# A change to a kernel

A Trainium2 kernel in raw Bass. Each change is traced through the code before it is run; then its result is given, and at the end why.

## The inputs

From the reference program:

~~~python
D_MODEL = 2048
BATCH = 1
SEQ = 512
DEPTH = 1
CHUNK = 64
HEAD_DIM = 128
SWA_Q_HEADS = 8
SWA_KV_HEADS = 2
SWA_GROUP = SWA_Q_HEADS // SWA_KV_HEADS
WINDOW = 128
WINDOW_CHUNKS = WINDOW // CHUNK
FOX_HEADS = 8
Q_BLOCK = 128
ROPE_THETA = 10000.0
D_FF = ((8 * D_MODEL // 3 + 255) // 256) * 256
EPS = 1e-6
NEG_INF = -1e30
SWA_Q_W = SWA_Q_HEADS * HEAD_DIM
SWA_KV_W = SWA_KV_HEADS * HEAD_DIM
FOX_W = FOX_HEADS * HEAD_DIM
IN_WIDTHS = (SWA_Q_W, SWA_KV_W, SWA_KV_W, FOX_W, FOX_W, FOX_W, FOX_HEADS, D_MODEL, D_MODEL)
IN_TOTAL = sum(IN_WIDTHS)
kernel_name = 'hybrid_swa_sink_fox_swiglu_adaln_block'
_drawn_inputs = setup_inputs
def setup_inputs(seed: int = 0) -> dict:
    key = jax.random.key(seed)
    ks = jax.random.split(key, 20)
    L, D = DEPTH, D_MODEL
    def nrm(k, shape, scale):
        return jax.random.normal(k, shape, jnp.float32) * scale
    return {
        'x': nrm(ks[0], (BATCH, SEQ, D), 1.0),
        'c': nrm(ks[1], (BATCH, D), 1.0),
        'w_ada': nrm(ks[2], (L, D, 6 * D), 0.5 * D ** -0.5),
        'b_ada': nrm(ks[3], (L, 6 * D), 0.01),
        'norm1_w': 1.0 + nrm(ks[4], (L, D), 0.02),
        'w_in': nrm(ks[5], (L, D, IN_TOTAL), D ** -0.5),
        'b_forget': 1.0 + nrm(ks[6], (L, FOX_HEADS), 0.5),
        'swa_q_norm_w': 1.0 + nrm(ks[7], (L, HEAD_DIM), 0.02),
        'swa_k_norm_w': 1.0 + nrm(ks[8], (L, HEAD_DIM), 0.02),
        'swa_sinks': nrm(ks[9], (L, SWA_Q_HEADS), 0.5),
        'fox_q_norm_w': 1.0 + nrm(ks[10], (L, HEAD_DIM), 0.02),
        'fox_k_norm_w': 1.0 + nrm(ks[11], (L, HEAD_DIM), 0.02),
        'w_o_swa': nrm(ks[12], (L, SWA_Q_W, D), SWA_Q_W ** -0.5),
        'w_o_fox': nrm(ks[13], (L, FOX_W, D), FOX_W ** -0.5),
        'w_out': nrm(ks[14], (L, D, D), D ** -0.5),
        'norm2_w': 1.0 + nrm(ks[15], (L, D), 0.02),
        'w_ffn_in': nrm(ks[16], (L, D, 2 * D_FF), D ** -0.5),
        'w_ffn_out': nrm(ks[17], (L, D_FF, D), D_FF ** -0.5),
    }
def setup_inputs(seed=0):
    import zlib
    import numpy as np
    out = dict(_drawn_inputs(seed))
    spreads = {}
    factors = {'b_ada': 5.848,
     'norm1_w': 8.0,
     'swa_q_norm_w': 8.0,
     'swa_k_norm_w': 8.0,
     'swa_sinks': 8.0,
     'fox_q_norm_w': 8.0,
     'fox_k_norm_w': 8.0,
     'norm2_w': 8.0}
    for name, (base, spread) in spreads.items():
        noise = np.random.default_rng([zlib.crc32(name.encode()), seed]).standard_normal(out[name].shape)
        drawn = base * np.exp(spread * noise) if base else spread * noise
        out[name] = __import__('jax').numpy.asarray(drawn.astype(out[name].dtype))
    for name, factor in factors.items():
        out[name] = (out[name] * factor).astype(out[name].dtype)
    return out
~~~

## The kernel

This version passes the check below. Parts that the changes do not touch are left out, as marked.

~~~python
from contextlib import ExitStack
import numpy as np
import concourse.bass as bass
from concourse import mybir
P = 128
ALU = mybir.AluOpType
ACT = mybir.ActivationFunctionType
F32 = mybir.dt.float32
F32R = mybir.dt.float32r
D = 2048
S = 512
TB = S // P
KD = D // P
DH = 128
HQ = 8
# ... lines 16 to 32 left out
UN = 2 * P
RING = 4
LEAD = 3
GK = 2
G_N = KD // GK
# ... lines 38 to 44 left out
ADA0_STEPS = 2 * D // UN
# ... lines 46 to 76 left out
def shape_constants():
# ... lines 78 to 80 left out
    cos, sin = np.cos(ang).T.astype(np.float32), np.sin(ang).T.astype(np.float32)
# ... lines 82 to 89 left out
def build_block(nc, x, c, w_ada, b_ada, norm1_w, w_in, b_forget, swa_q_norm_w, swa_k_norm_w,
                swa_sinks, fox_q_norm_w, fox_k_norm_w, w_o_swa, w_o_fox, w_out, norm2_w,
                w_ffn_in, w_ffn_out, consts, out):
    with ExitStack() as ctx:
        def sem(name):
            return ctx.enter_context(nc.semaphore(name))
        T = 4 * S
        arena_base = (nc.sbuf_base + 31) // 32 * 32
        arena_bytes = nc.sbuf_usable_end - arena_base
        def at(name, offset, cols, dt=F32):
            assert offset + 4 * cols <= arena_bytes, (name, offset, cols)
            return nc.alloc_sbuf_tensor_at(name, [P, cols], dt, offset=arena_base + offset)
        H = 0
        STORE = H + 2 * KD * T
        RAW = STORE + 36 * T
# ... lines 105 to 108 left out
        TAB = FORGET + 2 * T
        WORK = TAB + 2 * T
        h_hi = at("h_hi", H, KD * S, F32R)
        h_lo = at("h_lo", H + KD * T, KD * S, F32R)
        w_raw = at("w_raw", RAW, RING * UK * UN)
        w_hi = at("w_hi", WHI, RING * UK * UN, F32R)
# ... lines 115 to 121 stand in the diff
        val = at("val", STORE + 10 * T, 10 * S)
        qf = at("qf", STORE + 20 * T, 8 * S)
        kf = at("kf", STORE + 28 * T, 8 * S)
        of_hi = at("of_hi", STORE + 20 * T, 8 * S, F32R)
        of_lo = at("of_lo", STORE + 28 * T, 8 * S, F32R)
        oa_hi = at("oa_hi", STORE + 2 * T, 8 * S, F32R)
        oa_lo = at("oa_lo", STORE + 12 * T, 8 * S, F32R)
        x2 = at("x2", STORE + 8 * T, KD * S)
        r2 = at("r2", STORE + 35 * T, S)
        mov = at("mov", H, PAIRS * 2 * CW, F32R)
        blocks_of = [at("blocks0", STORE + 24 * T, 8 * HB), at("blocks1", STORE + 28 * T, 8 * HB)]
        ht = at("ht", STORE + 32 * T, 2 * S)
        u_stage = at("u_stage", STORE + 28 * T, 2 * CW, F32R)
        y_grp = [at("y_grp0", STORE + 28 * T, 4 * S), at("y_grp1", STORE + 32 * T, 4 * S)]
        out_st = at("out_st", H + 42 * T, 2 * TB * S)
        w_sum = [at("w_sum0", WHI + 14 * T, 4 * HB), at("w_sum1", FORGET + 7 * T, 4 * HB)]
        w_slot = [at("w_slot0", WHI, 2 * CW, F32R), at("w_slot1", WHI + 7 * T, 2 * CW, F32R),
                  at("w_slot2", FORGET, 2 * CW, F32R)]
        xr = at("xr", STORE + 24 * T, 4 * S)
        sq2 = at("sq2", STORE + 28 * T, 2 * S)
        sumsq = at("sumsq", STORE + 30 * T, S)
        small_all = at("small_all", SMALL, (FORGET - SMALL) // 4)
        small, o = {}, 0
        for name, cols in (("ident", P), ("ones", P), ("mod", 6 * KD), ("bada", 6 * KD), ("vec", 64),
# ... lines 146 to 152 stand in the diff
        ident, ones, mod, bada, vec = (small[n] for n in ("ident", "ones", "mod", "bada", "vec"))
# ... lines 154 to 160 stand in the diff
        sin = at("sin", TAB + T, S)
        foxmask = at("foxmask", TAB, S)
        swamask = at("swamask", TAB + T, 2 * P)
        ada_acc = at("ada_acc", WORK, 4 * UN)
        ramp_acc = [at("ramp_acc0", WORK, 4 * UN), at("ramp_acc1", TAB, 4 * UN)]
# ... lines 166 to 170 left out
        rs = at("rs", W4 + 2 * T, 2 * S)
        vecrows = at("vecrows", W4, 2 * P)
        diag = at("diag", W4 + 2 * T, S)
        fl_raw = at("fl_raw", W4 + 3 * T, KD * HQ)
        fl_hi = at("fl_hi", W4 + 3 * T + 4 * KD * HQ, KD * HQ, F32R)
        fl_lo = at("fl_lo", W4 + 3 * T + 8 * KD * HQ, KD * HQ, F32R)
        BW = TAB + T + 8 * P
# ... lines 178 to 182 left out
        fq_head = at("fq_head", BW + 40 * P + T, S, F32R)
        q_swa = at("q_swa", BW + 80 * P + T, S)
        gates = at("gates", W4, 4 * S)
        fz = at("fz", FORGET, 2 * S)
        bank = [ctx.enter_context(nc.psum_tensor(f"bank{b}", [P, S], F32)) for b in range(8)]
# ... lines 188 to 193 left out
        ada_mac, ada_summed, ada_cols = sem("ada_mac"), sem("ada_summed"), sem("ada_cols")
        col_copied, mod_ready, scale_ready = sem("col_copied"), sem("mod_ready"), sem("scale_ready")
        const_landed, vec_landed = sem("const_landed"), sem("vec_landed")
        x_landed = [sem(f"x_landed{t}") for t in range(TB)]
# ... lines 198 to 201 left out
        g_landed = [sem("g_landed0"), sem("g_landed1")]
        x_squared, r_root, r_ready, diag_ready = (
            sem("x_squared"), sem("r_root"), sem("r_ready"), sem("diag_ready"))
        x_turned, xt_copied, x_spilled, xn_ready = (
            sem("x_turned"), sem("xt_copied"), sem("x_spilled"), sem("xn_ready"))
# ... lines 207 to 219 stand in the diff
        p_scaled, p_turned, pt_act, pt_dve, v_copied, pv_done, o_hi_done, o_ready = (
            sem("p_scaled"), sem("p_turned"), sem("pt_act"), sem("pt_dve"), sem("v_copied"),
            sem("pv_done"), sem("o_hi_done"), sem("o_ready"))
        gate_spilled, gates_landed = sem("gate_spilled"), sem("gates_landed")
        m_step, m_hi_done, m_ready = sem("m_step"), sem("m_hi_done"), sem("m_ready")
# ... lines 225 to 248 left out
        def tile(t, n, width=S):
            if isinstance(n, int):
                return t[:, n * width:(n + 1) * width]
            return t[:, bass.ds(n * width, width)]
        def col(t, n, k=1):
            return t[:, n:n + k] if isinstance(n, int) else t[:, bass.ds(n, k)]
# ... lines 255 to 260 left out
        after = {id(a): b for a, b in zip((ph_a, ph_b, ph_c), (ph_b, ph_c, ph_d))}
# ... lines 262 to 279 left out
        def y_rotate(eng, y):
# ... lines 281 to 284 left out
            eng.tensor_tensor(hd, tile(rot, y), hd, ALU.mult).then_inc(y_chain, 1)
            eng.wait_ge(y_chain, n + 2)
            eng.tensor_tensor(tmp[0:half], hd[half:DH], sin[half:DH, :], ALU.mult).then_inc(y_chain, 1)
            eng.tensor_tensor(tmp[half:DH], hd[0:half], sin[0:half, :], ALU.mult).then_inc(y_chain, 1)
            eng.wait_ge(y_chain, n + 4)
            eng.tensor_tensor(hd, hd, cos[:], ALU.mult).then_inc(y_chain, 1)
            eng.wait_ge(y_chain, n + 5)
            dst = tile(rot, y) if isinstance(y, int) else rot[:, bass.ds((y - 1) * S + S, S)]
            eng.tensor_tensor(dst, hd, tmp, ALU.add).then_inc(y_chain, 1)
# ... lines 294 to 322 left out
        fox_at = [(4 + qb, 0) for qb in range(TB)]
# ... lines 324 to 328 left out
        def _(sp):
            sp.dma_start(ident[:], consts[:, 0:P]).then_inc(const_landed, 16)
            def load_x(tb):
                sp.dma_start(x_rows[:, tb * D:(tb + 1) * D], x_tb[tb]).then_inc(x_landed[tb], 16)
            def load(u, src, width=UN):
                dst = unit(w_raw, u).rearrange("p (k n) -> p k n", k=UK)
                sp.dma_start(dst[:, :, 0:width], src).then_inc(raw_landed[u % RING], 32)
            def load_pair(u, kq, col0, col1):
                dst = unit(w_raw, u).rearrange("p (k n) -> p k n", k=UK)
                for t, c0 in enumerate((col0, col1)):
                    sp.dma_start(dst[:, :, t * P:(t + 1) * P],
                                 w_in_k[:, kq * UK:(kq + 1) * UK, bass.ds(c0, P)]).then_inc(raw_landed[u % RING], 16)
            def load_ada(u, kq, c0):
                load(u, w_ada_k[:, kq * UK:(kq + 1) * UK, bass.ds(c0, UN)])
            def split(r):
                sp.wait_ge(lo_done, r + 1)
            def summed(a):
                sp.wait_ge(ada_mac, UK * (a + 1))
            def load_first(p):
                k0 = p * GK
                sp.dma_start(g_raw[:, (p % 2) * GK * 4 * P:(p % 2 + 1) * GK * 4 * P].rearrange("p (k n) -> p k n", k=GK),
                             w_in_k[:, k0:k0 + GK, KA0:KA0 + 4 * P]).then_inc(g_landed[p % 2], 16)
            def load_quarter(p, j):
                for b, c0, landed, n in ((j * UK, D, raw_landed, 32), (shift_block(j), 0, shift_landed, 16)):
                    sp.dma_start(ramp_w[:, b * UN:(b + UK) * UN].rearrange("p (k n) -> p k n", k=UK),
                                 w_ada_k[:, j * UK:(j + 1) * UK, c0 + p * UN:c0 + (p + 1) * UN]).then_inc(landed[j], n)
            load_quarter(0, 0)
            sp.wait_ge(vec_zeroed, 1)
            rows = [(c, 0), (norm1_w, KD), (norm2_w, 2 * KD)]
            for v, r0 in rows:
                sp.dma_start(vecrows[r0:r0 + KD, 0:P], v.rearrange("a (r p) -> (a r) p", p=P)).then_inc(vec_landed, 16)
            for n, w in enumerate((swa_q_norm_w, swa_k_norm_w, fox_q_norm_w, fox_k_norm_w)):
                sp.dma_start(vecrows[3 * KD + n:3 * KD + n + 1, 0:P], w).then_inc(vec_landed, 16)
            sp.dma_start(vecrows[0:6 * KD, P:2 * P], b_ada.rearrange("a (r p) -> (a r) p", p=P)).then_inc(vec_landed, 16)
            load_x(0)
            load_quarter(0, 1)
            load_x(1)
            load_quarter(0, 2)
            load_x(2)
# ... lines 368 to 374 stand in the diff
                    summed(2 * (STEP * (p - 1) + j) + 1)
                    load_quarter(p, j)
                    if j == 1:
# ... lines 378 to 384 stand in the diff
            sp.dma_start(sinks[:], swa_sinks.to_broadcast([P, HQ])).then_inc(tab_landed, 16)
            sp.dma_start(bf[0:HQ, :], b_forget.rearrange("a h -> h a")).then_inc(tab_landed, 16)
            with sp.Fori(0, A_I) as i:
                for j in range(A_N):
                    split(A_R + A_N * i + j - 2)
# ... lines 390 to 397 left out
            with sp.Fori(0, B_I) as i:
                for j in range(B_N):
                    split(B_R + B_N * i + j - RING)
                    load(B_U + j, w_in_k[:, (j % 4) * UK:(j % 4 + 1) * UK, bass.ds(G0 + (j // 4) * D + i * UN, UN)])
            split(C_R - 1)
            with sp.Fori(0, C_I) as i:
# ... lines 404 to 409 left out
            with sp.Fori(0, D_I) as i:
# ... lines 411 to 417 left out
            for v, (part, g, s, steps, p, ch, n) in enumerate(UNITS):
                if v >= RING:
                    sp.wait_ge(lo_p, v - RING + 1)
                    sp.wait_ge(sums_done, 3 * (v - RING + 1))
                dst = e_raw_slot(v).rearrange("p (k n) -> p k n", k=2)
                if part == 1:
                    for half, c0 in enumerate((DFF + g * HB, g * HB)):
                        sp.dma_start(dst[:, :, half * HB:(half + 1) * HB],
                                     w_fi_k[:, 2 * p:2 * p + 2, c0:c0 + HB]).then_inc(e_raw[v % RING], 16)
                else:
                    sp.dma_start(dst, w_fo_k[:, 2 * p:2 * p + 2, n * 2 * HB:(n + 1) * 2 * HB]
                                 ).then_inc(e_raw[v % RING], 16)
            for m in range(OG * TB):
                n, tb = divmod(m, TB)
                sp.wait_ge(o_copied, m + 1)
                sp.dma_start(out_tb[tb][:, n * S:(n + 1) * S],
                             tile(out_st, (n % 2) * TB + tb)).then_inc(out_stored[n % 2], 16)
            for q in range(2):
                sp.wait_ge(out_stored[q], 16 * TB * OG // 2)
        @block.tensor
        def _(pe):
            def gemm(r, slot, hi, lo, k0, banks, first, last, ready=None, reads=None, ks=range(UK)):
# ... lines 440 to 442 left out
                for k in ks:
                    if ready is not None:
                        pe.wait_ge(ready, reads(k0 + k))
                    for t, b in enumerate(banks):
# ... lines 447 to 451 left out
                        mm = nc.tensor.matmul(bank[b][:], lhsT=wlo[:, cols], rhs=xh, start=False, stop=last_k)
                if ks[-1] == UK - 1:
                    mm.then_inc(unit_done, 1)
            def cols_of_step(s):
                pe.wait_ge(ada_summed, s + 3)
                pe.wait_ge(col_copied, s + 1)
                for t in range(2):
                    mm = nc.tensor.matmul(bank[4][:, t:t + 1], lhsT=ada_sum[:, t * P:(t + 1) * P],
                                          rhs=ones[:, 0:1], start=True, stop=True)
                mm.then_inc(ada_cols, 1)
            pe.wait_ge(const_landed, 16)
            pe.wait_ge(ones_set, 1)
            pe.wait_ge(vec_landed, 16 * 8)
            nc.tensor.transpose(bank[5][:, 0:P], vecrows[:, 0:P], ident[:])
# ... lines 466 to 478 stand in the diff
                for t in range(2):
                    k = 2 * p + t
                    for tb in range(TB):
                        mm = nc.tensor.matmul(bank[2 + t][:, tb * P:(tb + 1) * P],
                                              lhsT=x_rows[:, tb * D + k * P:tb * D + (k + 1) * P],
                                              rhs=diag[:, tb * P:(tb + 1) * P], start=True, stop=True)
# ... lines 485 to 491 stand in the diff
                                              lhsT=ramp_acc[p % 2][:, n * 2 * UN + t * P:n * 2 * UN + (t + 1) * P],
                                              rhs=ones[:, 0:1], start=n == 0, stop=n == 1)
                mm.then_inc(ada_cols, 2)
            def first_unit(p, kk):
                if kk == 0:
                    pe.wait_ge(lo_done, p + 1)
                k = GK * p + kk
                pe.wait_ge(h_ready, k + 3)
                whi, wlo = unit(w_hi, p % 2), unit(w_lo, p % 2)
                xh, xl = tile(h_hi, k), tile(h_lo, k)
                for t, b in ((0, 6), (2, 7), (None, 5), (1, 0), (3, 1)):
                    if t is None:
                        wh, wl, dst = fl_hi[:, k * HQ:(k + 1) * HQ], fl_lo[:, k * HQ:(k + 1) * HQ], bank[b][0:HQ, :]
                    else:
                        cols = slice((kk * 4 + t) * P, (kk * 4 + t + 1) * P)
                        wh, wl, dst = whi[:, cols], wlo[:, cols], bank[b][:]
                    nc.tensor.matmul(dst, lhsT=wh, rhs=xh, start=k == 0, stop=False)
                    nc.tensor.matmul(dst, lhsT=wh, rhs=xl, start=False, stop=False)
                    mm = nc.tensor.matmul(dst, lhsT=wl, rhs=xh, start=False, stop=k == KD - 1)
                    if t == 2 and k == KD - 1:
                        mm.then_inc(y0_done, 1)
                if kk == GK - 1:
                    mm.then_inc(unit_done, 1)
# ... lines 515 to 530 stand in the diff
                    pe.wait_ge(first_evicted, 1)
                else:
                    pe.wait_ge(act_evicted, evicted)
                    pe.wait_ge(first_evicted, 2)
                pe.wait_ge(y_stats, y + 1)
                nc.tensor.matmul(bank[6][:], lhsT=ones[:], rhs=tile(sq, 0), start=True, stop=True)
                for tb in range(TB):
                    mm = nc.tensor.transpose(bank[7][:, tb * P:(tb + 1) * P],
                                             sq[:, S + tb * P:S + (tb + 1) * P], ident[:])
                mm.then_inc(y_posts, 1)
            y_post(0, None)
            with pe.Fori(0, A_I) as i:
                for j in range(A_N):
                    if j == 0:
                        pe.wait_ge(act_evicted, 2 * i + 2)
                    if j == 4:
                        pe.wait_ge(act_evicted, 2 * i + 3)
                        pe.wait_ge(first_evicted, 2)
# ... lines 549 to 554 left out
                    if j == 4:
                        pe.wait_ge(act_evicted, 2 * i + 4)
                        pe.wait_ge(first_evicted, 3)
                        pe.wait_ge(col_copied, ADA_A + 2 * i + 2)
                        for t in range(2):
                            mm = nc.tensor.matmul(bank[4 + t][:], lhsT=ones[:], rhs=tile(sq, t),
                                                  start=True, stop=True)
                        mm.then_inc(x_posts, 1)
# ... lines 563 to 566 left out
            def probabilities(where, n):
                pe.wait_ge(p_scaled, n)
                for b, (bk, cb) in enumerate(where):
                    mm = nc.tensor.transpose(bank[bk][:, cb * P:(cb + 1) * P], logits[:, b * P:(b + 1) * P], ident[:])
                mm.then_inc(p_turned, 1)
            def weighted_values(blocks, n):
# ... lines 573 to 576 left out
                for qb, b0 in enumerate(starts(blocks)):
                    for m, kb in enumerate(blocks[qb]):
                        mm = nc.tensor.matmul(bank[4][:, qb * P:(qb + 1) * P], lhsT=v_head[:, kb * P:(kb + 1) * P],
                                              rhs=pt[:, (b0 + m) * P:(b0 + m + 1) * P],
                                              start=m == 0, stop=m == len(blocks[qb]) - 1)
                mm.then_inc(pv_done, 1)
            with pe.Fori(0, B_I) as h:
                for j in range(B_N):
# ... lines 585 to 590 left out
                    if j == 0:
# ... lines 592 to 594 left out
                        pe.wait_ge(y_stats, KVH + HQ + 1)
                        pe.wait_ge(col_copied, ADA_C + 1)
                        for qb in range(TB):
# ... lines 598 to 600 left out
                            mm = nc.tensor.matmul(bank[4 + qb][:, 0:n], lhsT=fq_head[:, qb * P:(qb + 1) * P],
                                                  rhs=fk_rows[:, 0:n], start=False, stop=True)
                        mm.then_inc(s_done, 1)
                    if j == 2:
                        probabilities(fox_pt, 2 * h + 1)
                    if j == 3:
                        weighted_values(fox_blocks, 2 * h + 1)
                        pe.wait_ge(q_copied, 2 * h + 2)
                        for qb in range(TB):
                            bk, c0 = swa_at[qb]
                            kb = swa_blocks[qb]
                            mm = nc.tensor.matmul(bank[bk][:, c0:c0 + len(kb) * P],
# ... lines 613 to 615 left out
                        mm.then_inc(s_done, 1)
# ... lines 617 to 645 left out
            pe.wait_ge(col_copied, ADA_D + 2 * D_I + 1)
            nc.tensor.matmul(bank[4][:], lhsT=ones[:], rhs=sumsq[:], start=True, stop=False)
            for t in range(2):
                pe.wait_ge(x2_squared, KD - 1 + t)
                mm = nc.tensor.matmul(bank[4][:], lhsT=ones[:], rhs=tile(sq2, t), start=False, stop=t == 1)
            mm.then_inc(r2_sum, 1)
# ... lines 652 to 657 left out
            def turn_block(g, tb, bk):
# ... lines 659 to 661 left out
                for q in range(4):
                    mm = nc.tensor.transpose(bank[bk][:, q * P:(q + 1) * P],
                                             y_grp[n % 2][:, q * S + tb * P:q * S + (tb + 1) * P], ident[:])
                mm.then_inc(o_turned, 1)
            pe.wait_ge(x2_done, KD + 4)
            pe.wait_ge(r2_root, 1)
            for v, (part, g, s, steps, p, ch, n) in enumerate(UNITS):
# ... lines 669 to 674 left out
                for idx, (bk, wb, qb) in enumerate(products):
# ... lines 676 to 678 left out
                    for t in range(2):
# ... lines 680 to 686 left out
                        mm = nc.tensor.matmul(dst, lhsT=wl, rhs=xh, start=False, stop=last, skip_group_check=True)
                    if last and idx < BLOCKS - 1:
                        mm.then_inc(prod_done, 1)
                mm.then_inc(e_unit, 1)
                if ch == len(CHUNKS) - 1 and n > 0 and s >= 2:
                    if (n - 1) * TB + s - 2 > 0:
                        pe.wait_ge(o_copied, (n - 1) * TB + s - 2)
                    turn_block(g - 1, s - 2, 7)
            pe.wait_ge(o_copied, (OG - 1) * TB)
            for tb in range(TB):
                turn_block(FG + len(CHUNKS) * OG - 1, tb, (7, 0, 5, 1)[tb])
        @block.scalar
        def _(act):
            def split(ph, i, j, last):
# ... lines 701 to 708 left out
                nc.scalar.activation(view[1], view[0], ACT.Copy).then_inc(hi_done, 1)
            def copy_cols(s):
                act.wait_ge(ada_cols, s + 2)
                act.wait_ge(mod_ready, s + 1)
                nc.scalar.activation(colraw[:], bank[4][:, 0:2], ACT.Copy).then_inc(col_copied, 1)
            act.wait_ge(vecs_copied, 1)
            nc.scalar.activation(cact[:], vec[:, 0:KD], ACT.Silu).then_inc(cact_done, 1)
            for tb in range(TB):
                act.wait_ge(x_landed[tb], 16)
                if tb:
# ... lines 719 to 729 stand in the diff
                act.wait_ge(h_full, n + 1)
                nc.scalar.activation(tile(h_hi, k), tile(whole, t), ACT.Copy).then_inc(h_hi_done, 1)
            act.wait_ge(fl_landed, 16)
            nc.scalar.activation(fl_hi[:], fl_raw[:], ACT.Copy).then_inc(fl_hi_done, 1)
            for p in range(G_N):
                act.wait_ge(g_landed[p % 2], 16 * (p // 2 + 1))
                if p >= 2:
                    act.wait_ge(unit_done, p - 1)
# ... lines 738 to 747 stand in the diff
            def y_evict(y, b, done=None):
                nc.scalar.activation(tile(sq, 0), bank[b][:], ACT.Square)
                w = 0 if isinstance(y, int) and y < KVH else 1
                nc.scalar.activation(tile(rot, y), bank[b][:], ACT.Identity, scale=wy[:, w:w + 1])
                nc.scalar.activation(tile(sq, 1), bank[b + 1][:], ACT.Copy).then_inc(done or act_evicted, 1)
            def y_roots(y):
                act.wait_ge(y_posts, y + 1)
                nc.scalar.activation(tile(rs, 0), bank[6][:], ACT.Sqrt, bias=eps[:], scale=1.0 / DH).then_inc(y_rooted, 1)
                nc.scalar.activation(tile(val, y), bank[7][:], ACT.Copy).then_inc(y_stats, 1)
            def spill_x():
                for k in range(0, KD, 4):
                    act.dma_start(x_fm[k:k + 4].rearrange("k p s -> p k s"),
                                  x_raw[:, k * S:(k + 4) * S].rearrange("p (k s) -> p k s", k=4)
                                  ).then_inc(x_spilled, 16)
            act.wait_ge(unit_done, G_N - 1)
            split(ph_a, 0, 0 - LEAD, False)
            act.wait_ge(weights_ready, 1)
            act.wait_ge(y0_done, 1)
            y_evict(0, 6, first_evicted)
            act.wait_ge(unit_done, G_N)
            act.wait_ge(ada_mac, UK * STEP * ADA0_STEPS)
            split(ph_a, 0, 1 - LEAD, False)
            y_roots(0)
            y_evict(1, 0, first_evicted)
# ... lines 772 to 775 left out
            nc.scalar.activation(fz[0:HQ, S:2 * S], bank[5][0:HQ, :], ACT.Identity, bias=bf[0:HQ, :]
                                 ).then_inc(first_evicted, 1)
            def forget():
                for n, (f, b) in enumerate(((ACT.Exp, 0.0), (ACT.Ln, ones[0:HQ, 0:1]))):
                    act.wait_ge((f_dve, f_act)[n], 2 - n)
                    nc.scalar.activation(fz[0:HQ, 0:S], fz[0:HQ, 0:S], f, bias=b).then_inc(f_act, 1)
            def heads(i, last):
                for j in range(A_N):
# ... lines 784 to 790 left out
                    if j == 4:
# ... lines 792 to 795 left out
                        nc.scalar.activation(tile(qf, i), bank[2][:], ACT.Identity, scale=wx[:, 0:1])
                        nc.scalar.activation(tile(kf, i), bank[3][:], ACT.Identity,
                                             scale=wx[:, 1:2]).then_inc(act_evicted, 1)
                    if j == 5:
                        act.wait_ge(x_posts, i + 1)
                        act.wait_ge(y_chain, 6 * i + 12)
                        for t in range(2):
                            nc.scalar.activation(tile(rs, t), bank[4 + t][:], ACT.Sqrt, bias=eps[:],
                                                 scale=1.0 / DH).then_inc(x_stats if t else x_rooted, 1)
# ... lines 805 to 827 left out
            def high_output(dst, n):
                act.wait_ge(pv_done, n + 2)
                nc.scalar.activation(dst, bank[4][:], ACT.Copy).then_inc(o_hi_done, 1)
            def head_pair(h, last):
                for j in range(B_N):
# ... lines 833 to 835 left out
                    if j == 3:
                        act.wait_ge(p_turned, 2 * h + 1)
                        nc.scalar.activation(pt[:, 4 * P:7 * P], bank[5][:, 0:3 * P], ACT.Copy)
                        nc.scalar.activation(pt[:, 7 * P:10 * P], bank[6][:, 0:3 * P], ACT.Copy).then_inc(pt_act, 1)
# ... lines 840 to 891 left out
            def h2_block(s):
                if s >= 2:
                    act.wait_ge(q_ready, s - 1)
                for t in range(2):
# ... lines 896 to 898 left out
                    nc.scalar.activation(dst, tile(ht, t).rearrange("p (b n) -> p b n", n=HB), ACT.Identity,
                                         scale=a2[:, k:k + 1], bias=mod[:, 3 * KD + k:3 * KD + k + 1]
# ... lines 901 to 937 left out
            def copy_out(m, bk):
                n, tb = divmod(m, TB)
                act.wait_ge(o_turned, m + 1)
                if n >= 2 and tb == 0:
                    act.wait_ge(out_stored[n % 2], 16 * TB * (n // 2))
                nc.scalar.activation(tile(out_st, (n % 2) * TB + tb), bank[bk][:], ACT.Copy).then_inc(o_copied, 1)
# ... lines 944 to 975 left out
        def _(dve):
            v = nc.vector
            def split(ph, i, j, last):
# ... lines 979 to 985 left out
                v.tensor_tensor(lo, raw, hi.bitcast(F32), ALU.subtract).then_inc(lo_done, 1)
# ... lines 987 to 991 left out
            def mac(s, kq, u, uses, accs, s_set, strict):
                dve.wait_ge(raw_landed[u % RING], (u // RING + uses) * 32 + 32)
                w = unit(w_raw, u)
                for k in range(UK):
                    acc = accs[:, (2 * s_set + k % 2) * UN:(2 * s_set + k % 2 + 1) * UN]
                    wk, ck = w[:, k * UN:(k + 1) * UN], cact[:, kq * UK + k:kq * UK + k + 1]
                    if kq == 0 and k < 2:
                        if k == 0:
                            dve.wait_ge(ada_summed, s + (2 if strict else 1))
                        v.tensor_scalar(acc, wk, ck, None, ALU.mult).then_inc(ada_mac, 1)
                    else:
                        dve.wait_ge(ada_mac, s * STEP * UK + kq * UK + k - 1)
                        v.scalar_tensor_tensor(out=acc, in0=wk, scalar=ck, in1=acc, op0=ALU.mult,
                                               op1=ALU.add).then_inc(ada_mac, 1)
            v.memset(vecrows[:], 0.0).then_inc(vec_zeroed, 1)
            v.memset(eps[:], EPS)
            v.memset(ones[:], 1.0).then_inc(ones_set, 1)
# ... lines 1009 to 1011 left out
            for r0 in (64, 96):
                v.memset(fq_rows[r0:r0 + HQ, :].bitcast(F32), 1.0)
            v.memset(fk_rows[32:32 + HQ, :].bitcast(F32), 1.0).then_inc(f_dve, 1)
            dve.wait_ge(vecs_turned, 1)
            v.tensor_copy(vec[:], bank[5][:, 0:64]).then_inc(vecs_copied, 1)
            v.tensor_copy(bada[:], bank[5][:, P:P + 6 * KD]).then_inc(vecs_copied, 1)
            dve.wait_ge(vecs_copied, 2)
            n0 = 3 * KD
            v.tensor_copy(wy[:, 0:1], vec[:, n0 + 1:n0 + 2])
            v.tensor_scalar(wy[:, 1:2], vec[:, n0:n0 + 1], SCALE, None, ALU.mult)
            v.tensor_scalar(wx[:, 0:1], vec[:, n0 + 2:n0 + 3], SCALE, None, ALU.mult)
            v.tensor_copy(wx[:, 1:2], vec[:, n0 + 3:n0 + 4]).then_inc(weights_ready, 1)
            dve.wait_ge(cact_done, 1)
            ramp_blocks = ramp_w[:].rearrange("p (b n) -> p b n", n=UN)
            def ramp_mac(p, m):
                j, k = m // UK, m % UK
                if k == 0:
                    dve.wait_ge(raw_landed[j], 32 * (p + 1))
                    dve.wait_ge(shift_landed[j], 16 * (p + 1))
                b, apart = j * UK + k, shift_block(j) - j * UK
                wk, ck = ramp_blocks[:, b:b + apart + 1:apart, :], cact[:, m:m + 1]
# ... lines 1033 to 1039 stand in the diff
                    v.scalar_tensor_tensor(out=acc, in0=wk, scalar=ck, in1=acc, op0=ALU.mult,
                                           op1=ALU.add).then_inc(ada_mac, 2)
            def first_low(p):
                dve.wait_ge(hi_done, p + 1)
                v.tensor_tensor(unit(w_lo, p % 2), g_raw[:, (p % 2) * UK * UN:(p % 2 + 1) * UK * UN],
                                unit(w_hi, p % 2).bitcast(F32), ALU.subtract).then_inc(lo_done, 1)
            def h_low(k):
                dve.wait_ge(h_hi_done, k + 1)
                v.tensor_tensor(tile(h_lo, k), tile(full, k % 2), tile(h_hi, k).bitcast(F32),
                                ALU.subtract).then_inc(h_ready, 1)
# ... lines 1050 to 1058 stand in the diff
                    v.reciprocal(rr[:], rr[:]).then_inc(r_ready, 1)
                    dve.wait_ge(r_ready, 1)
# ... lines 1061 to 1072 stand in the diff
                dve.wait_ge(y_rooted, y + 1)
                v.reciprocal(tile(rs, 0), tile(rs, 0)).then_inc(y_chain, 1)
            y_norm(0)
            f0, z = fz[0:HQ, 0:S], fz[0:HQ, S:2 * S]
            def forget():
                dve.wait_ge(f_act, 2)
                v.scalar_tensor_tensor(out=z, in0=z, scalar=0.0, in1=f0, op0=ALU.min,
                                       op1=ALU.subtract).then_inc(f_dve, 1)
                dve.wait_ge(f_dve, 3)
                v.tensor_tensor_scan(f0, z, z, 0.0, ALU.add, ALU.min).then_inc(f_dve, 1)
# ... lines 1083 to 1086 left out
                v.tensor_tensor(fq_rows[32:32 + HQ, :], f0, hi, ALU.subtract)
                v.tensor_scalar(fk_rows[64:64 + HQ, :], hi, -1.0, None, ALU.mult).then_inc(f_dve, 1)
                dve.wait_ge(f_dve, 6)
                v.tensor_scalar(fk_rows[96:96 + HQ, :], fq_rows[32:32 + HQ, :].bitcast(F32), -1.0, None, ALU.mult)
# ... lines 1091 to 1093 left out
            def heads(i, last):
                for j in range(A_N):
# ... lines 1096 to 1098 left out
                    if j == 2 and last:
                        dve.wait_ge(first_evicted, 3)
                        v.scalar_tensor_tensor(out=f0, in0=z, scalar=-1.0, in1=z, op0=ALU.mult,
# ... lines 1102 to 1110 left out
            def forget_rows(h):
                v.tensor_scalar(fq_head[:], fq_rows[:].bitcast(F32), col(sel, h), None, ALU.mult).then_inc(fq_done, 1)
# ... lines 1113 to 1115 left out
            def masked(blocks, where, mask, n, stats, h=None):
                dve.wait_ge(masks_landed, 32)
                if h is not None:
                    dve.wait_ge(sink_set, h + 1)
                dve.wait_ge(s_done, n)
                v.memset(negmax[:], 0.0)
                for qb, b0 in enumerate(starts(blocks)):
                    bk, c0 = where[qb]
# ... lines 1124 to 1129 left out
                if h is None:
                    v.tensor_scalar(negmax[:], rowmax[:], -1.0, None, ALU.mult).then_inc(negmax_done, 1)
                else:
                    v.tensor_scalar(negmax[:], rowmax[:], sinkcol[:], -1.0, ALU.max, ALU.mult).then_inc(negmax_done, 1)
            def normalise(blocks, n, h=None):
                dve.wait_ge(p_done, n)
                if h is not None:
                    v.tensor_tensor(rowsum[:], rowsum[:], esink[:], ALU.add).then_inc(sums_added, 1)
                    dve.wait_ge(sums_added, h + 1)
                v.reciprocal(rinv[:], rowsum[:]).then_inc(rinv_done, 1)
# ... lines 1140 to 1144 left out
            def low_output(dst, hi, n):
                dve.wait_ge(o_hi_done, n)
                v.tensor_tensor(dst, bank[4][:], hi.bitcast(F32), ALU.subtract).then_inc(o_ready, 1)
            def head_pair(h, last):
                v.tensor_copy(sinkcol[:], col(sinks, h)).then_inc(sink_set, 1)
# ... lines 1150 to 1281 left out
            def evict(g, w):
# ... lines 1283 to 1285 left out
                v.tensor_tensor(c12, bank[5][:], c11, ALU.subtract).then_inc(ev_dve, 1)
                dve.wait_ge(prod_done, 6 * g + 3)
                v.tensor_tensor(c11, bank[1][:], c11, ALU.add).then_inc(ev_dve, 1)
                dve.wait_ge(prod_done, 6 * g + 4)
                dve.wait_ge(ev_dve, 7 * g + 1)
                v.tensor_tensor(c21, bank[6][:], c12, ALU.add).then_inc(ev_dve, 1)
                dve.wait_ge(ev_act, 2 * g + 2)
                v.tensor_tensor(c12, c12, d, ALU.add).then_inc(ev_dve, 1)
                dve.wait_ge(ev_dve, 7 * g + 3)
                v.tensor_tensor(d, c21, d, ALU.add).then_inc(ev_dve, 1)
                dve.wait_ge(prod_done, 6 * g + 6)
                v.tensor_tensor(c21, bank[3][:], c21, ALU.add).then_inc(ev_dve, 1)
                dve.wait_ge(e_unit, w + 1)
                dve.wait_ge(ev_dve, 7 * g + 4)
                v.tensor_tensor(c12, bank[2][:], c12, ALU.subtract).then_inc(ev_dve, 1)
            def u_product(g):
                dve.wait_ge(ev_dve, 7 * g + 6)
                for t in range(2):
                    dve.wait_ge(sg_done, 2 * g + t + 1)
                    dst = blk(b0, 2 - 2 * t, 2)
                    v.tensor_tensor(dst, blk(b0, 4 + 2 * t, 2), dst, ALU.mult).then_inc(u_mul, 1)
# ... lines 1307 to 1310 left out
            def accumulate(g, blocks):
# ... lines 1312 to 1314 left out
                for b in blocks:
# ... lines 1316 to 1319 left out
                    v.scalar_tensor_tensor(out=y, in0=blk(b0, b), scalar=mod[:, m:m + 1], in1=y,
                                           op0=ALU.mult, op1=ALU.add).then_inc(y_acc, 1)
# ... lines 1322 to 1361 left out
                if g is not None and g < FG:
                    u_low(g)
            accumulate(ends(NV - 1), (4, 5, 0, 1, 2, 3, 6, 7))
        @block.gpsimd
        def _(pool):
# ... lines 1367 to 1374 stand in the diff
            pool.sem_inc(x2_done, 4)
            pool.sem_inc(m_step, 6)
            def add_halves(s, accs, s_set):
                pool.wait_ge(ada_mac, s * (STEP * UK) + STEP * UK)
                pool.wait_ge(ada_cols, s + 1)
                even, odd = (accs[:, (2 * s_set + n) * UN:(2 * s_set + n + 1) * UN] for n in range(2))
                g.tensor_tensor(ada_sum[:], even, odd, ALU.add).then_inc(ada_summed, 1)
            def add_bias(s, ct):
                pool.wait_ge(col_copied, s + 2)
                g.tensor_tensor(col(mod, ct, 2), colraw[:], col(bada, ct, 2), ALU.add).then_inc(mod_ready, 1)
# ... lines 1385 to 1402 stand in the diff
                s = ADA_A + 2 * i
                add_halves(s, ada_acc, 0)
                y_rotate(pool, i + 1)
                add_bias(s, 2 * ADA_A + 4 * i)
                add_halves(s + 1, ada_acc, 1)
                pool.wait_ge(x_chain, 4 * i + 6)
                for t, hd in enumerate((qf, kf)):
                    g.tensor_tensor(tile(hd, i), tile(hd, i), tile(rs, t), ALU.mult).then_inc(x_chain, 1)
# ... lines 1411 to 1415 left out
            c0 = P + 2 * S
            pool.dma_start(foxmask[:], consts[:, c0:c0 + S]).then_inc(masks_landed, 16)
            pool.dma_start(swamask[:], consts[:, c0 + S:c0 + S + 2 * P]).then_inc(masks_landed, 16)
# ... lines 1419 to 1442 left out
            g.memset(sumsq[:], 0.0).then_inc(sumsq_zero, 1)
            pool.wait_ge(sumsq_zero, 1)
            def add_squares(d):
                for t in range(2):
                    pool.wait_ge(x2_squared, 2 * d + t + 1)
                    pool.wait_ge(x2_summed, 2 * d + t + 2)
                    g.tensor_tensor(sumsq[:], sumsq[:], tile(sq2, t), ALU.add).then_inc(x2_summed, 1)
# ... lines 1450 to 1466 left out
            def load_y(k):
# ... lines 1468 to 1473 left out
                elif k >= 2:
                    pool.wait_ge(o_turned, TB * (k - 2 - OG * (len(CHUNKS) - 1) + 1))
# ... lines 1476 to 1509 left out
~~~

## The check

Each version is built for the chip and then run in the instruction-level simulator with its race detector on. The run must end, and the outputs must be finite and agree with the reference within bounds. A version can fail by a data race, a semaphore race, a deadlock, NaN or inf, wrong values, a read of memory that it has not written, or a refusal by the build. The simulator fills memory that was never written with NaN and refuses most reads of bytes that still belong to an earlier tile.

## Change 1, to the kernel above

~~~diff
--- before.py
+++ after.py
@@ -115,7 +115,7 @@
         w_lo = at("w_lo", WLO, RING * UK * UN, F32R)
         ramp_w = at("ramp_w", RAW, 3 * RING * UK * UN)
         x_rows = at("x_rows", STORE, TB * D)
-        junk = at("junk", STORE + 16 * T, D)
+        junk = at("junk", H + 28 * T, D)
         g_raw = at("g_raw", STORE + 16 * T, 2 * GK * 4 * P)
         x_raw = at("x_raw", STORE + 20 * T, KD * S)
         rot = at("rot", STORE, 10 * S)
@@ -146,7 +146,7 @@
                            ("cact", KD), ("a1", KD), ("a2", KD), ("wy", 2), ("wx", 2), ("sinks", HQ),
                            ("sel", HQ), ("bf", 1), ("eps", 1), ("ss", TB), ("rr", TB), ("colraw", 2),
                            ("rowmax", TB), ("negmax", TB), ("rowsum", TB), ("esink", TB), ("rinv", TB),
-                           ("sinkcol", 1), ("colr", 4)):
+                           ("sinkcol", 1)):
             small[name] = small_all[:, o:o + cols]
             o += cols
         assert SMALL + 4 * o <= FORGET
@@ -154,7 +154,7 @@
         cact, a1, a2, wy, wx = (small[n] for n in ("cact", "a1", "a2", "wy", "wx"))
         sinks, sel, bf, eps, ss, rr = (small[n] for n in ("sinks", "sel", "bf", "eps", "ss", "rr"))
         colraw, rowmax, negmax, rowsum = (small[n] for n in ("colraw", "rowmax", "negmax", "rowsum"))
-        esink, rinv, sinkcol, colr = (small[n] for n in ("esink", "rinv", "sinkcol", "colr"))
+        esink, rinv, sinkcol = (small[n] for n in ("esink", "rinv", "sinkcol"))
         fq_rows = at("fq_rows", FORGET, S, F32R)
         fk_rows = at("fk_rows", FORGET + T, S, F32R)
         cos = at("cos", TAB, S)
@@ -207,13 +207,13 @@
         h_full, h_hi_done, h_ready = sem("h_full"), sem("h_hi_done"), sem("h_ready")
         act_evicted = sem("act_evicted")
         tab_landed, vec_zeroed, y_rooted, x_rooted = sem("tab_landed"), sem("vec_zeroed"), sem("y_rooted"), sem("x_rooted")
-        sink_set, sumsq_zero, a1_step = sem("sink_set"), sem("sumsq_zero"), sem("a1_step")
+        sink_set, sumsq_zero = sem("sink_set"), sem("sumsq_zero")
         f_act, f_dve, rows_zeroed = sem("f_act"), sem("f_dve"), sem("rows_zeroed")
         y_posts, y_stats, y_chain = sem("y_posts"), sem("y_stats"), sem("y_chain")
         x_posts, x_stats, x_chain = sem("x_posts"), sem("x_stats"), sem("x_chain")
         masks_landed = sem("masks_landed")
         fl_landed, fl_hi_done, fl_ready = sem("fl_landed"), sem("fl_hi_done"), sem("fl_ready")
-        y0_done, first_evicted = sem("y0_done"), sem("first_evicted")
+        y0_done, first_evicted, ramp_mod = sem("y0_done"), sem("first_evicted"), sem("ramp_mod")
         q_copied, fq_done = sem("q_copied"), sem("fq_done")
         s_done, s_stats, negmax_done, p_done, sums_added, rinv_done = (
             sem("s_done"), sem("s_stats"), sem("negmax_done"), sem("p_done"), sem("sums_added"), sem("rinv_done"))
@@ -368,7 +368,6 @@
             load_quarter(0, 3)
             load_x(3)
             sp.dma_start(fl_raw[:].rearrange("p (k n) -> p k n", k=KD), w_in_k[:, :, FL0:FL0 + HQ]).then_inc(fl_landed, 16)
-            sp.wait_ge(x_squared, TB)
             load_first(0)
             for p in range(1, G_N):
                 for j in range(STEP):
@@ -378,7 +377,7 @@
                         if p >= 2:
                             split(p - 2)
                         load_first(p)
-            sp.wait_ge(col_copied, 2 * G_N + 1)
+            sp.wait_ge(ramp_mod, 2 * G_N)
             sp.dma_start(cos[:], consts[:, P:P + S]).then_inc(tab_landed, 16)
             sp.dma_start(sin[:], consts[:, P + S:P + 2 * S]).then_inc(tab_landed, 16)
             sp.dma_start(sel[:], consts[:, CONST_W - HQ:CONST_W]).then_inc(tab_landed, 16)
@@ -466,13 +465,14 @@
             nc.tensor.transpose(bank[5][:, P:2 * P], vecrows[:, P:2 * P], ident[:]).then_inc(vecs_turned, 1)
             for tb in range(TB):
                 pe.wait_ge(x_landed[tb], 16)
-            for k in range(KD):
-                if k >= 4:
-                    pe.wait_ge(xt_copied, k - 3)
-                for tb in range(TB):
-                    mm = nc.tensor.transpose(bank[k % 4][:, tb * P:(tb + 1) * P],
-                                             x_rows[:, tb * D + k * P:tb * D + (k + 1) * P], ident[:])
-                mm.then_inc(x_turned, 1)
+                for q in range(4):
+                    n = 4 * tb + q
+                    if n >= 4:
+                        pe.wait_ge(xt_copied, n - 3)
+                    for k in range(4 * q, 4 * q + 4):
+                        mm = nc.tensor.transpose(bank[q][:, k % 4 * P:(k % 4 + 1) * P],
+                                                 x_rows[:, tb * D + k * P:tb * D + (k + 1) * P], ident[:])
+                    mm.then_inc(x_turned, 1)
             def normalised(p):
                 if p:
                     pe.wait_ge(h_full, 2 * p)
@@ -485,7 +485,8 @@
                 mm.then_inc(xn_ready, 1)
             def ramp_cols(p):
                 pe.wait_ge(ada_mac, 2 * UK * STEP * (p + 1))
-                pe.wait_ge(col_copied, 2 * p + 1)
+                if p:
+                    pe.wait_ge(ramp_mod, 2 * p)
                 for t in range(4):
                     for n in range(2):
                         mm = nc.tensor.matmul(bank[4][:, t:t + 1],
@@ -515,16 +516,16 @@
             pe.wait_ge(xt_copied, KD)
             pe.wait_ge(vecs_copied, 2)
             pe.wait_ge(diag_ready, TB)
-            pe.wait_ge(fl_ready, 1)
             normalised(0)
             for p in range(G_N):
                 ramp_cols(p)
                 if p:
-                    first_unit(p - 1, 0)
                     first_unit(p - 1, 1)
+                else:
+                    pe.wait_ge(fl_ready, 1)
+                first_unit(p, 0)
                 if p < G_N - 1:
                     normalised(p + 1)
-            first_unit(G_N - 1, 0)
             first_unit(G_N - 1, 1)
             def y_post(y, evicted):
                 if isinstance(y, int) and y == 0:
@@ -719,11 +720,15 @@
                     act.wait_ge(x_squared, tb)
                 nc.scalar.activation(junk[:], x_rows[:, tb * D:(tb + 1) * D], ACT.Square,
                                      accum_out=ss[:, tb:tb + 1]).then_inc(x_squared, 1)
-            act.wait_ge(x_squared, TB)
-            nc.scalar.activation(rr[:], ss[:], ACT.Sqrt, bias=eps[:], scale=1.0 / D).then_inc(r_root, 1)
-            for k in range(KD):
-                act.wait_ge(x_turned, k + 1)
-                nc.scalar.activation(tile(x_raw, k), bank[k % 4][:], ACT.Copy).then_inc(xt_copied, 1)
+                if tb == TB - 1:
+                    act.wait_ge(x_squared, TB)
+                    nc.scalar.activation(rr[:], ss[:], ACT.Sqrt, bias=eps[:], scale=1.0 / D).then_inc(r_root, 1)
+                for q in range(4):
+                    act.wait_ge(x_turned, 4 * tb + q + 1)
+                    nc.scalar.activation(x_raw[:].rearrange("p (k n) -> p k n", k=KD)[:, 4 * q:4 * q + 4,
+                                                                                     tb * P:(tb + 1) * P],
+                                         bank[q][:].rearrange("p (k n) -> p k n", k=4), ACT.Copy
+                                         ).then_inc(xt_copied, 1)
             def h_tile(n, k, t, src, a, b, whole):
                 act.wait_ge(h_ready, n + 1)
                 nc.scalar.activation(tile(whole, t), src, ACT.Identity, scale=a, bias=b).then_inc(h_full, 1)
@@ -738,10 +743,20 @@
                 nc.scalar.activation(unit(w_hi, p % 2), g_raw[:, (p % 2) * UK * UN:(p % 2 + 1) * UK * UN],
                                      ACT.Copy).then_inc(hi_done, 1)
                 act.wait_ge(ada_cols, 2 * p + 3)
-                act.wait_ge(mod_ready, 2 * p + 1)
-                nc.scalar.activation(colr[:], bank[4][:, 0:4], ACT.Copy).then_inc(col_copied, 2)
+                for r0, c0 in ((KD, 0), (0, 2)):
+                    for t in range(2):
+                        n = r0 + 2 * p + t
+                        mod_op = nc.scalar.activation(mod[:, n:n + 1], bank[4][:, c0 + t:c0 + t + 1], ACT.Identity,
+                                                      bias=bada[:, n:n + 1])
+                    mod_op.then_inc(ramp_mod, 1)
+                act.wait_ge(ramp_mod, 2 * p + 1)
+                for t in range(2):
+                    n = KD + 2 * p + t
+                    a1_op = nc.scalar.activation(a1[:, 2 * p + t:2 * p + t + 1], mod[:, n:n + 1], ACT.Identity,
+                                                 scale=vec[:, n:n + 1], bias=vec[:, n:n + 1])
+                a1_op.then_inc(scale_ready, 1)
                 act.wait_ge(xn_ready, p + 1)
-                act.wait_ge(mod_ready, 2 * p + 3)
+                act.wait_ge(ramp_mod, 2 * p + 2)
                 act.wait_ge(scale_ready, p + 1)
                 for t in range(2):
                     h_tile(2 * p + t, 2 * p + t, t, bank[2 + t][:], col(a1, 2 * p + t), col(mod, 2 * p + t), full)
@@ -1033,7 +1048,7 @@
                 acc = ramp_acc[p % 2][:, m % 2 * 2 * UN:(m % 2 + 1) * 2 * UN].rearrange("p (b n) -> p b n", n=UN)
                 if m < 2:
                     if p >= 2:
-                        dve.wait_ge(col_copied, 2 * p - 1)
+                        dve.wait_ge(ramp_mod, 2 * p - 2)
                     v.tensor_scalar(acc, wk, ck, None, ALU.mult).then_inc(ada_mac, 2)
                 else:
                     dve.wait_ge(ada_mac, 2 * (UK * STEP * p + m - 1))
@@ -1050,9 +1065,13 @@
             for p in range(G_N):
                 for m in range(UK * STEP):
                     ramp_mac(p, m)
-                    if p and m in (8, 11):
-                        h_low(2 * (p - 1) + (0 if m == 8 else 1))
-                    if p and m == 13:
+                    if p == 1 and m == 1:
+                        dve.wait_ge(fl_hi_done, 1)
+                        v.tensor_tensor(fl_lo[:], fl_raw[:], fl_hi[:].bitcast(F32), ALU.subtract).then_inc(fl_ready, 1)
+                        first_low(0)
+                    if p and m in (5, 7):
+                        h_low(2 * (p - 1) + (0 if m == 5 else 1))
+                    if p and m == 12:
                         first_low(p)
                 if p == 0:
                     dve.wait_ge(r_root, 1)
@@ -1061,12 +1080,9 @@
                     for tb in range(TB):
                         v.tensor_scalar(diag[:, tb * P:(tb + 1) * P], ident[:], rr[:, tb:tb + 1], None,
                                         ALU.mult).then_inc(diag_ready, 1)
-                    dve.wait_ge(fl_hi_done, 1)
-                    v.tensor_tensor(fl_lo[:], fl_raw[:], fl_hi[:].bitcast(F32), ALU.subtract).then_inc(fl_ready, 1)
-                    first_low(0)
             for t in range(2):
                 h_low(2 * (G_N - 1) + t)
-            dve.wait_ge(col_copied, 2 * G_N + 1)
+            dve.wait_ge(ramp_mod, 2 * G_N)
             for j in range(LEAD):
                 split(ph_a, 0, j - LEAD, False)
             def y_norm(y):
@@ -1367,8 +1383,10 @@
             g = nc.gpsimd
             pool.sem_inc(ada_summed, 2 + ADA0_STEPS)
             pool.sem_inc(act_evicted, 3)
-            for s in (ada_cols, col_copied, mod_ready, y_stats):
+            for s in (ada_cols, y_stats):
                 pool.sem_inc(s, 1)
+            pool.sem_inc(mod_ready, 1 + ADA0_STEPS)
+            pool.sem_inc(col_copied, 1 + ADA0_STEPS)
             for s in (h_ready, pv_done, o_ready, m_ready, x2_summed):
                 pool.sem_inc(s, 2)
             pool.sem_inc(x_chain, 4)
@@ -1385,18 +1403,6 @@
             def step(s, accs, s_set, ct):
                 add_halves(s, accs, s_set)
                 add_bias(s, ct)
-            def ramp_mod(p):
-                pool.wait_ge(col_copied, 2 * p + 3)
-                g.tensor_tensor(col(mod, KD + 2 * p, 2), colr[:, 0:2], col(bada, KD + 2 * p, 2), ALU.add
-                                ).then_inc(mod_ready, 1)
-                g.tensor_tensor(col(mod, 2 * p, 2), colr[:, 2:4], col(bada, 2 * p, 2), ALU.add).then_inc(mod_ready, 1)
-                pool.wait_ge(mod_ready, 2 * p + 2)
-                g.tensor_tensor(col(a1, 2 * p, 2), col(mod, KD + 2 * p, 2), ones[:, 0:2], ALU.add).then_inc(a1_step, 1)
-                pool.wait_ge(a1_step, p + 1)
-                g.tensor_tensor(col(a1, 2 * p, 2), col(a1, 2 * p, 2), col(vec, KD + 2 * p, 2),
-                                ALU.mult).then_inc(scale_ready, 1)
-            for p in range(G_N):
-                ramp_mod(p)
             pool.wait_ge(tab_landed, 16 * 5)
             y_rotate(pool, 0)
             with pool.Fori(0, A_I) as i:
~~~

### Trace

**Step 1. Hunks in order.**
- `junk`: STORE+16T to H+28T. `colr` and `a1_step` go; semaphore `ramp_mod` comes.
- SP: `wait_ge(x_squared, TB)` before `load_first(0)` goes; the table loads wait on `ramp_mod` 16.
- PE: x transposes run per row block, four columns to banks 0 to 3. `ramp_cols` waits on `ramp_mod`. `fl_ready` moves, and `first_unit(p, 0)` runs in trip p.
- ACT: copies interleave with squares; ACT writes `mod` and `a1` itself.
- DVE: waits use `ramp_mod`; `fl_lo`, `first_low` and `h_low` move.
- Pool: `mod_ready` and `col_copied` are raised by 1+ADA0_STEPS; function `ramp_mod` goes.

**Step 2. Does the new `junk` hit live bytes?** T is 2048 bytes. `junk` is 8192 bytes, 4T, so H+28T to H+32T, which is `h_lo` tiles 12 to 15. Their first write is `h_low(12)`, after `wait_ge(h_hi_done, 13)`. ACT raises that count only after its own `wait_ge(x_squared, TB)`, so all four squares have completed. Each square waits for the previous one, which orders the write after write. No other printed early buffer lies there.

**Step 3. The removed SP wait.** `g_raw` is STORE+16T to 20T. `x_rows` ends at 16T and `x_raw` starts at 20T. Of the early buffers only the old `junk` shared it, so `load_first(0)` needs nothing. `load_first(1)` takes slot 1. `load_first(2)` follows `split(0)`, lo_done>=1, hence both readers of slot 0 are finished. At p=7, `split(5)` waits for lo_done 6, which is `first_low(5)`.

**Step 4. Transposes.** n=4tb+q. For n=4 (tb=1, q=0) bank 0 is rewritten after xt_copied>=1, its copy 0. For n=15 the wait is 12, the copy of n=11 in bank 3. ACT waits x_turned 4tb+q+1, that is n+1. The four matmuls fill columns k%4*P of bank q, and the copy places column group 4q..4q+3 at `tb*P`, so x_raw tile k holds rows tb at columns tb*P, as before. Output is fp32 SBUF and input fp32 PSUM, legal for ScalarE. The total is 16=KD, so `wait_ge(xt_copied, KD)` still covers banks 0 to 3 before `normalised(0)`. PE needs only the copy four back, so no cycle arises.

**Step 5. Are `mod` and `a1` right?** `ramp_cols` puts scale columns in 0,1 and shift in 2,3. The pairs (KD,0) and (0,2) match the removed Pool code. `a1 = vec*mod + vec` equals (mod+1)*vec, and `vec` row KD+2p+t is norm1_w through `rows`. The skill's ScalarE activation page gives func(scale*in+bias) with [128,1] operands, so both pointer operands are legal. `wait_ge(ramp_mod, 2*p + 1)` covers the scale pair: the first pair raises the count to 2p+1, its increment sitting on the second op of a FIFO queue. Shift needs 2p+2, and `a1` has scale_ready p+1.

**Step 6. Is `bada` written before ACT reads it?** ACT itself waited only for vecs_copied 1. Its wait on ada_cols 3 follows `ramp_cols(0)`, and PE passed `wait_ge(vecs_copied, 2)` before that. This closes it.

**Step 7. Bank 4 and the accumulators.** `ramp_cols(p)` waits ramp_mod 2p, so both ACT reads of p-1 are finished. At p=0 nothing has used bank 4. DVE trip p>=2 waits 2p-2, the end of ACT trip p-2, which came after the PE read of `ramp_acc[p % 2]`. For p=7 that is 12, the end of trip 5. The cos and sin loads overwrite `ramp_acc1` at TAB after ramp_mod 16, the end of trip 7.

**Step 8. Can the early raises release someone?** ADA0_STEPS=4096/256=16, so `mod_ready` and `col_copied` reach 17, the old totals. The first wait they could loosen is `cols_of_step(16)`: it wants col_copied 17, now true at once, and ada_summed 19. The latter starts at 18 and needs `add_halves(16)`, which needs ada_mac 272 and ada_cols 17. The ramp ends at 256, so the rest comes from DVE after `wait_ge(ramp_mod, 2 * G_N)`. ACT's bank 4 reads are over. `copy_cols(16)` wants ada_cols 18, which follows that. Its increment is also ordered after Pool's raises, so 18 cannot be reached by another mix. ada_cols keeps 1 plus 2 per trip: 3 at p=0, 17 at the end. Waits left out keep the old totals.

**Step 9. Does the new PE order form a cycle?** Trip 0: `ramp_cols(0)` needs ada_mac 32, DVE trip 0. `fl_ready` comes at DVE trip 1, m=1, which needs fl_hi_done and hi_done 1. ACT gives both before its ada_cols wait, and their own waits are on DMAs. Quarters of trip 1 need only DVE trip 0. `first_unit(0,0)` needs h_ready 3, `h_low(0)` at DVE trip 1, m=5; ACT writes tile 0 after xn_ready 1, already issued. `normalised(1)` then waits h_full 2.

Middle, PE trip 3: `first_unit(2,1)` needs h_ready 8, `h_low(5)`, at DVE trip 3, m=7, already passed since ada_mac is 128. `first_unit(3,0)` needs `h_low(6)` at DVE trip 4, m=5. DVE trip 4 starts on ramp_mod 6, ACT trip 2. Tile 6 needs xn_ready 4, from PE trip 2. DVE trip 4, m=12 needs hi_done 5, and ACT trip 4 needs unit_done 3, `first_unit(2,1)`, already issued.

Last: `first_unit(7,0)` needs `h_low(14)`, after DVE's loop; tile 14 needs `normalised(7)` from trip 6. Nothing runs backwards.

**Step 10. Is a weight or h slot overwritten early?** ACT writes `w_hi` slot p%2 after unit_done p-1, unit p-2 whole, since the increment is at kk=1. `first_low(p)` waits for that ACT write. `h_tile(n)` waits h_ready n+1, which with the start of 2 is `h_low(n-2)`. Matmul order per bank stays k=0..15, with start only at k=0. `y0_done` still follows banks 6 and 7. `first_low(0)` comes before `first_unit(0,0)` by lo_done 1. `shift_block` is left out; the slots used are unchanged, but their placement against `w_hi` cannot be checked here.

**Step 11. Pool.** It now goes straight to `tab_landed` 80, which SP gives after the ramp. No printed line still names `colr` or `a1_step`, and the function called ramp_mod is gone, so the name has one meaning.

**Step 12. Weighing.** No fault was found. The riskiest access is ACT reading bank 4 into `mod` beside PE's next writes, closed by `pe.wait_ge(ramp_mod, 2 * p)` in the ramp and by DVE's wait for 16 after it. The remaining risk lies in left-out lines. The forecast is that the version passes.

Verdict before the run: it passes the check (chance of passing: 87 in 100).

### Result

The version passed the check.

## Why change 1 passed

A near version failed with a semaphore race:

~~~text
SemaphoreRace: Activation (I-15296) waits for semaphore $111 mod_ready >= 2, which can be met by Pool (I-23863) (incremented it to 1), Activation (I-15292) (incremented it to 2) and also by Activation (I-15292) (incremented it to 2), Activation (I-15294) (incremented it to 3): on hardware the wait may pass after either.
~~~

From that version to this one:

~~~diff
--- before.py
+++ after.py
@@ -214,5 +214,5 @@
         masks_landed = sem("masks_landed")
         fl_landed, fl_hi_done, fl_ready = sem("fl_landed"), sem("fl_hi_done"), sem("fl_ready")
-        y0_done, first_evicted = sem("y0_done"), sem("first_evicted")
+        y0_done, first_evicted, ramp_mod = sem("y0_done"), sem("first_evicted"), sem("ramp_mod")
         q_copied, fq_done = sem("q_copied"), sem("fq_done")
         s_done, s_stats, negmax_done, p_done, sums_added, rinv_done = (
@@ -378,5 +378,5 @@
                             split(p - 2)
                         load_first(p)
-            sp.wait_ge(mod_ready, 2 * G_N + 1)
+            sp.wait_ge(ramp_mod, 2 * G_N)
             sp.dma_start(cos[:], consts[:, P:P + S]).then_inc(tab_landed, 16)
             sp.dma_start(sin[:], consts[:, P + S:P + 2 * S]).then_inc(tab_landed, 16)
@@ -487,5 +487,5 @@
                 pe.wait_ge(ada_mac, 2 * UK * STEP * (p + 1))
                 if p:
-                    pe.wait_ge(mod_ready, 2 * p + 1)
+                    pe.wait_ge(ramp_mod, 2 * p)
                 for t in range(4):
                     for n in range(2):
@@ -749,6 +749,6 @@
                         mod_op = nc.scalar.activation(mod[:, n:n + 1], bank[4][:, c0 + t:c0 + t + 1], ACT.Identity,
                                                       bias=bada[:, n:n + 1])
-                    mod_op.then_inc(mod_ready, 1)
-                act.wait_ge(mod_ready, 2 * p + 2)
+                    mod_op.then_inc(ramp_mod, 1)
+                act.wait_ge(ramp_mod, 2 * p + 1)
                 for t in range(2):
                     n = KD + 2 * p + t
@@ -757,5 +757,5 @@
                 a1_op.then_inc(scale_ready, 1)
                 act.wait_ge(xn_ready, p + 1)
-                act.wait_ge(mod_ready, 2 * p + 3)
+                act.wait_ge(ramp_mod, 2 * p + 2)
                 act.wait_ge(scale_ready, p + 1)
                 for t in range(2):
@@ -1049,5 +1049,5 @@
                 if m < 2:
                     if p >= 2:
-                        dve.wait_ge(mod_ready, 2 * p - 1)
+                        dve.wait_ge(ramp_mod, 2 * p - 2)
                     v.tensor_scalar(acc, wk, ck, None, ALU.mult).then_inc(ada_mac, 2)
                 else:
@@ -1083,5 +1083,5 @@
             for t in range(2):
                 h_low(2 * (G_N - 1) + t)
-            dve.wait_ge(mod_ready, 2 * G_N + 1)
+            dve.wait_ge(ramp_mod, 2 * G_N)
             for j in range(LEAD):
                 split(ph_a, 0, j - LEAD, False)
@@ -1384,6 +1384,7 @@
             pool.sem_inc(ada_summed, 2 + ADA0_STEPS)
             pool.sem_inc(act_evicted, 3)
-            for s in (ada_cols, mod_ready, y_stats):
+            for s in (ada_cols, y_stats):
                 pool.sem_inc(s, 1)
+            pool.sem_inc(mod_ready, 1 + ADA0_STEPS)
             pool.sem_inc(col_copied, 1 + ADA0_STEPS)
             for s in (h_ready, pv_done, o_ready, m_ready, x2_summed):
~~~

The easiest place to break is the count for ACT's new `mod` writes. Before the change Pool alone raised `mod_ready`: its initial `sem_inc`, then its own adds. Now ACT writes `mod`, and the near version let ACT raise `mod_ready` too, while Pool still gave it an initial 1.

Its wait `act.wait_ge(mod_ready, 2 * p + 2)` is 2 at p=0. The message shows two mixes: Pool (I-23863) to 1 and Activation (I-15292) to 2, or I-15292 and I-15294, likely the scale and shift pairs. Nothing printed orders Pool's initial increment before ACT's. The deciding rule, that one wait must not be meetable by different increments when one that it did not count is ordered neither after the wait nor after those it counted, fits the message.

The passing version uses `mod_op.then_inc(ramp_mod, 1)`. No other printed line raises `ramp_mod`, so 2p+1 can only mean the scale pair of trip p and 2p+2 the shift pair; the Trainium skill makes ScalarE's queue strict FIFO. Pool keeps `mod_ready` to itself, with `pool.sem_inc(mod_ready, 1 + ADA0_STEPS)` giving 17, the old 1 + 2·8. `col_copied` also starts at 17, and ACT's first later increment needs `ada_cols` 18, which follows Pool's first `add_halves`.

By count, the near wait could not pass before the scale pair, since its threshold already included Pool's 1 (not run on a chip).

The trace in hindsight. The forecast was right. Steps 5, 7 and 8 carried it: the `ramp_mod` thresholds, the reuse of bank 4 and the accumulators, and the start values of 17. The main reason was only partly stated. Step 8 asked whether "another mix" could reach 18, but for `col_copied`; no step asked who else raises `ramp_mod`, and step 12 ranked bank 4 first rather than the shared count. Step 10 left the placement of `shift_block` open because its line is left out; the pass settles that for the simulator only.

To carry over. When work that signals a semaphore moves to another engine, list every incrementer of that semaphore, initial `sem_inc` calls included, and check for each wait that no other mix of unordered increments reaches its value.
